# mLSTM stage: broadcasting the negated running maximum to all partitions through a DRAM round trip instead of a TensorE matmul

A Trainium2 kernel in raw Bass, reviewed for correctness before it was run.

## The reference

~~~python
import jax, jax.numpy as jnp
from jax import lax
import numpy as np
D_MODEL = 2048
BATCH = 1
SEQ = 256
DEPTH = 1
A_HEADS = 16
A_HEAD_DIM = 128
A_KV_RANK = 256
IDX_HEADS = 16
IDX_DIM = 64
TOPK_MAX = 256
Q_BLOCK = 128
M_HEADS = 8
M_QK_DIM = 128
M_V_DIM = 256
M_CHUNK = 64
N_GROUPS = 4
EXPERTS_PER_GROUP = 4
N_EXPERTS = N_GROUPS * EXPERTS_PER_GROUP
TOP_K_IN_GROUP = 2
EXPERT_FF = 512
PLE_DIM = 256
LN_EPS = 1e-5
DN_ALPHA = (2 * DEPTH) ** 0.25
DN_BETA = (8 * DEPTH) ** -0.25
_SPLITS = (
    ('a_q', A_HEADS * A_HEAD_DIM),
    ('a_ckv', A_KV_RANK),
    ('i_q', IDX_HEADS * IDX_DIM),
    ('i_k', IDX_DIM),
    ('i_w', IDX_HEADS),
    ('m_q', M_HEADS * M_QK_DIM),
    ('m_k', M_HEADS * M_QK_DIM),
    ('m_v', M_HEADS * M_V_DIM),
    ('m_o', M_HEADS * M_V_DIM),
    ('m_i', M_HEADS),
    ('m_f', M_HEADS),
    ('g_a', D_MODEL),
    ('g_m', D_MODEL),
)
IN_WIDTH = sum(n for _, n in _SPLITS)
kernel_name = 'hybrid_dsa_mlstm_hmoe_deepnorm'
F32 = jnp.float32
def _split_cols(a):
    offs = np.cumsum([n for _, n in _SPLITS])[:-1].tolist()
    return jnp.split(a, offs, axis=-1)
def layer_norm(x, g, b):
    xf = x.astype(F32)
    mu = jnp.mean(xf, -1, keepdims=True)
    var = jnp.mean(jnp.square(xf - mu), -1, keepdims=True)
    return ((xf - mu) * lax.rsqrt(var + LN_EPS) * g.astype(F32) + b.astype(F32)).astype(x.dtype)
def rms_norm(x, g):
    xf = x.astype(F32)
    return (xf * lax.rsqrt(jnp.mean(jnp.square(xf), -1, keepdims=True) + LN_EPS) * g.astype(F32)).astype(x.dtype)
def alibi_slopes(n):
    return jnp.exp2(-8.0 * jnp.arange(1, n + 1, dtype=F32) / n)
def dsa_attention(q, kv, iq, ik, iw):
    B, S = q.shape[0], q.shape[1]
    n_keep = min(TOPK_MAX, S // 4)
    n_blocks = S // Q_BLOCK
    slopes = alibi_slopes(A_HEADS)
    key_pos = jnp.arange(S)
    ikf = ik.astype(F32)
    def block(i):
        t0 = i * Q_BLOCK
        qb = lax.dynamic_slice_in_dim(q, t0, Q_BLOCK, axis=1).astype(F32)
        iqb = lax.dynamic_slice_in_dim(iq, t0, Q_BLOCK, axis=1).astype(F32)
        iwb = lax.dynamic_slice_in_dim(iw, t0, Q_BLOCK, axis=1).astype(F32)
        qpos = t0 + jnp.arange(Q_BLOCK)
        rel = jax.nn.relu(jnp.einsum('bqhd,bsd->bqhs', iqb, ikf) * IDX_DIM ** -0.5)
        score = jnp.einsum('bqh,bqhs->bqs', iwb * IDX_HEADS ** -0.5, rel)
        causal = key_pos[None, :] <= qpos[:, None]
        score = jnp.where(causal[None], score, -jnp.inf)
        _, sel = lax.top_k(score, n_keep)
        kv_sel = jax.vmap(lambda kvb, ib: kvb[ib])(kv, sel).astype(F32)
        k_sel, v_sel = kv_sel[..., :A_HEAD_DIM], kv_sel[..., A_HEAD_DIM:]
        logits = jnp.einsum('bqhd,bqnd->bqhn', qb, k_sel) * A_HEAD_DIM ** -0.5
        dist = (qpos[None, :, None] - sel).astype(F32)
        logits = logits - slopes[None, None, :, None] * dist[:, :, None, :]
        valid = sel <= qpos[None, :, None]
        logits = jnp.where(valid[:, :, None, :], logits, -jnp.inf)
        probs = jax.nn.softmax(logits, axis=-1)
        return jnp.einsum('bqhn,bqnd->bqhd', probs, v_sel).astype(q.dtype)
    out = lax.map(block, jnp.arange(n_blocks))
    return out.transpose(1, 0, 2, 3, 4).reshape(B, S, A_HEADS * A_HEAD_DIM)
def mlstm(q, k, v, i_pre, f_pre):
    B, S, H, dk = q.shape
    dv = v.shape[-1]
    L = M_CHUNK
    nc = S // L
    def chunks(a):
        return a.astype(F32).reshape(B, nc, L, H, -1).transpose(0, 3, 1, 2, 4)
    def gchunks(a):
        return a.astype(F32).reshape(B, nc, L, H).transpose(0, 3, 1, 2)
    qc = chunks(q) * dk ** -0.5
    kc = chunks(k)
    vc = chunks(v)
    li = gchunks(i_pre)
    lf = jax.nn.log_sigmoid(gchunks(f_pre))
    bcum = jnp.cumsum(lf, axis=-1)
    b_last = bcum[..., -1]
    tri = jnp.tril(jnp.ones((L, L), dtype=bool))
    dmat = jnp.where(tri, bcum[..., :, None] - bcum[..., None, :] + li[..., None, :], -jnp.inf)
    w_end = b_last[..., None] - bcum + li
    a_end = jnp.max(w_end, axis=-1)
    kw = kc * jnp.exp(w_end - a_end[..., None])[..., None]
    def step(carry, xs):
        C, n, m = carry
        q_c, kw_c, v_c, a_c, bl_c = xs
        inter_num = jnp.einsum('bhlk,bhkv->bhlv', q_c, C)
        inter_den = jnp.einsum('bhlk,bhk->bhl', q_c, n)
        m_new = jnp.maximum(bl_c + m, a_c)
        decay = jnp.exp(bl_c + m - m_new)
        scale = jnp.exp(a_c - m_new)
        C_new = decay[..., None, None] * C + scale[..., None, None] * jnp.einsum('bhlk,bhlv->bhkv', kw_c, v_c)
        n_new = decay[..., None] * n + scale[..., None] * jnp.sum(kw_c, axis=-2)
        return (C_new, n_new, m_new), (inter_num, inter_den, m)
    init = (jnp.zeros((B, H, dk, dv), F32), jnp.zeros((B, H, dk), F32), jnp.zeros((B, H), F32))
    xs = (jnp.moveaxis(qc, 2, 0), jnp.moveaxis(kw, 2, 0), jnp.moveaxis(vc, 2, 0),
          jnp.moveaxis(a_end, 2, 0), jnp.moveaxis(b_last, 2, 0))
    _, (inter_num, inter_den, m_prev) = lax.scan(step, init, xs)
    inter_num = jnp.moveaxis(inter_num, 0, 2)
    inter_den = jnp.moveaxis(inter_den, 0, 2)
    m_prev = jnp.moveaxis(m_prev, 0, -1)
    inter_log = bcum + m_prev[..., None]
    m_row = jnp.maximum(inter_log, jnp.max(dmat, axis=-1))
    inter_w = jnp.exp(inter_log - m_row)
    intra_w = jnp.exp(dmat - m_row[..., None]) * jnp.einsum('bhcjk,bhcsk->bhcjs', qc, kc)
    num = inter_w[..., None] * inter_num + jnp.einsum('bhcjs,bhcsv->bhcjv', intra_w, vc)
    den = inter_w * inter_den + jnp.sum(intra_w, axis=-1)
    h = num / jnp.maximum(jnp.abs(den), jnp.exp(-m_row))[..., None]
    return h.transpose(0, 2, 3, 1, 4).reshape(B, S, H * dv)
def hier_moe(x, w_grp, b_grp, w_exp, b_exp, w_gate, w_up, w_down):
    B, S, D = x.shape
    xt = x.reshape(-1, D)
    xf = xt.astype(F32)
    grp_prob = jax.nn.softmax(xf @ w_grp.astype(F32) + b_grp.astype(F32), axis=-1)
    g_p, g_idx = lax.top_k(grp_prob, 1)
    exp_logits = (xf @ w_exp.astype(F32) + b_exp.astype(F32)).reshape(-1, N_GROUPS, EXPERTS_PER_GROUP)
    in_grp = jnp.take_along_axis(exp_logits, g_idx[:, :, None], axis=1)[:, 0]
    e_prob = jax.nn.softmax(in_grp, axis=-1)
    e_p, e_idx = lax.top_k(e_prob, TOP_K_IN_GROUP)
    e_p = e_p / jnp.sum(e_p, axis=-1, keepdims=True)
    w_in_grp = jnp.einsum('tk,tke->te', e_p, jax.nn.one_hot(e_idx, EXPERTS_PER_GROUP, dtype=F32))
    combine = (g_p[:, :, None] * jax.nn.one_hot(g_idx[:, 0], N_GROUPS, dtype=F32)[:, :, None]
               * w_in_grp[:, None, :]).reshape(-1, N_EXPERTS)
    hg = jnp.einsum('td,edf->tef', xt, w_gate)
    hu = jnp.einsum('td,edf->tef', xt, w_up)
    h = jax.nn.silu(hg) * hu * combine[:, :, None].astype(hg.dtype)
    return jnp.einsum('tef,efd->td', h, w_down).reshape(B, S, D)
def setup_inputs(seed: int = 0) -> dict:
    key = jax.random.key(seed)
    ks = jax.random.split(key, 24)
    def w(k, shape, fan_in, scale=1.0):
        return jax.random.normal(k, shape, F32) * (scale * fan_in ** -0.5)
    def noise(k, shape, s):
        return jax.random.normal(k, shape, F32) * s
    return {
        'x': jax.random.normal(ks[0], (BATCH, SEQ, D_MODEL), F32),
        'p': jax.random.normal(ks[1], (DEPTH, BATCH, SEQ, PLE_DIM), F32),
        'w_in': w(ks[2], (DEPTH, D_MODEL, IN_WIDTH), D_MODEL),
        'kv_norm': 1.0 + noise(ks[3], (DEPTH, A_KV_RANK), 0.02),
        'w_ukv': w(ks[4], (DEPTH, A_KV_RANK, 2 * A_HEAD_DIM), A_KV_RANK),
        'm_i_bias': noise(ks[5], (DEPTH, M_HEADS), 0.1),
        'm_f_bias': 3.0 + noise(ks[6], (DEPTH, M_HEADS), 0.5),
        'w_proj_a': w(ks[7], (DEPTH, A_HEADS * A_HEAD_DIM, D_MODEL), A_HEADS * A_HEAD_DIM),
        'w_proj_m': w(ks[8], (DEPTH, M_HEADS * M_V_DIM, D_MODEL), M_HEADS * M_V_DIM),
        'w_out': w(ks[9], (DEPTH, D_MODEL, D_MODEL), D_MODEL, DN_BETA),
        'ln1_g': 1.0 + noise(ks[10], (DEPTH, D_MODEL), 0.02),
        'ln1_b': noise(ks[11], (DEPTH, D_MODEL), 0.02),
        'w_grp': w(ks[12], (DEPTH, D_MODEL, N_GROUPS), D_MODEL),
        'b_grp': noise(ks[13], (DEPTH, N_GROUPS), 0.01),
        'w_exp': w(ks[14], (DEPTH, D_MODEL, N_EXPERTS), D_MODEL),
        'b_exp': noise(ks[15], (DEPTH, N_EXPERTS), 0.01),
        'w_gate': w(ks[16], (DEPTH, N_EXPERTS, D_MODEL, EXPERT_FF), D_MODEL),
        'w_up': w(ks[17], (DEPTH, N_EXPERTS, D_MODEL, EXPERT_FF), D_MODEL),
        'w_down': w(ks[18], (DEPTH, N_EXPERTS, EXPERT_FF, D_MODEL), EXPERT_FF, DN_BETA),
        'w_ple': w(ks[19], (DEPTH, PLE_DIM, D_MODEL), PLE_DIM, DN_BETA),
        'w_ple_gate': w(ks[20], (DEPTH, D_MODEL, D_MODEL), D_MODEL),
        'ln2_g': 1.0 + noise(ks[21], (DEPTH, D_MODEL), 0.02),
        'ln2_b': noise(ks[22], (DEPTH, D_MODEL), 0.02),
    }
def reference(x, p, w_in, kv_norm, w_ukv, m_i_bias, m_f_bias, w_proj_a, w_proj_m, w_out, ln1_g, ln1_b,
              w_grp, b_grp, w_exp, b_exp, w_gate, w_up, w_down, w_ple, w_ple_gate, ln2_g, ln2_b):
    B, S, _ = x.shape
    h = x
    for l in range(DEPTH):
        (a_q, a_ckv, i_q, i_k, i_w, m_q, m_k, m_v, m_o, m_i, m_f, g_a, g_m) = _split_cols(h @ w_in[l])
        kv = rms_norm(a_ckv, kv_norm[l]) @ w_ukv[l]
        y_a = dsa_attention(a_q.reshape(B, S, A_HEADS, A_HEAD_DIM), kv,
                            i_q.reshape(B, S, IDX_HEADS, IDX_DIM), i_k, i_w)
        y_m = mlstm(m_q.reshape(B, S, M_HEADS, M_QK_DIM), m_k.reshape(B, S, M_HEADS, M_QK_DIM),
                    m_v.reshape(B, S, M_HEADS, M_V_DIM), m_i + m_i_bias[l], m_f + m_f_bias[l])
        y_m = (y_m * jax.nn.sigmoid(m_o.astype(F32))).astype(h.dtype)
        mix = jax.nn.sigmoid(g_a) * (y_a @ w_proj_a[l]) + jax.nn.sigmoid(g_m) * (y_m @ w_proj_m[l])
        h = layer_norm(DN_ALPHA * h + mix @ w_out[l], ln1_g[l], ln1_b[l])
        ff = hier_moe(h, w_grp[l], b_grp[l], w_exp[l], b_exp[l], w_gate[l], w_up[l], w_down[l])
        ple = (p[l] @ w_ple[l]) * jax.nn.sigmoid(h @ w_ple_gate[l])
        h = layer_norm(DN_ALPHA * h + ff + ple, ln2_g[l], ln2_b[l])
    return h
_drawn_inputs = setup_inputs
def setup_inputs(seed=0):
    import zlib
    import numpy as np
    out = dict(_drawn_inputs(seed))
    spreads = {}
    factors = {'kv_norm': 8.0,
     'b_grp': 26.759,
     'b_exp': 32.25,
     'ln2_g': 7.636,
     'ln2_b': 7.802,
     'm_i_bias': 3.492}
    for name, (base, spread) in spreads.items():
        noise = np.random.default_rng([zlib.crc32(name.encode()), seed]).standard_normal(out[name].shape)
        drawn = base * np.exp(spread * noise) if base else spread * noise
        out[name] = __import__('jax').numpy.asarray(drawn.astype(out[name].dtype))
    for name, factor in factors.items():
        out[name] = (out[name] * factor).astype(out[name].dtype)
    return out
~~~

## The kernel before

This version passed the check below.

Parts that the change does not touch are left out, as marked.

~~~python
from contextlib import ExitStack
import concourse.bass as bass
from concourse import mybir
F32 = mybir.dt.float32
F32R = mybir.dt.float32r
I32 = mybir.dt.int32
ALU = mybir.AluOpType
ACT = mybir.ActivationFunctionType
AX = mybir.AxisListType.X
P = 128
NT = 2
TOK = NT * P
D = 2048
KT = D // P
NC = 512
HEADS, DH = 16, 128
RANK = 256
IH, ID = 16, 64
MH, MQ, MV = 8, 128, 256
GROUPS, EPG, FF = 4, 4, 512
NE = GROUPS * EPG
PLE = 256
EPS = 1e-5
ALPHA = 2.0 ** 0.25
NEG = -1.0e30
PAD = -2.0e38
TAKEN = -3.0e38
C_Q, C_IDX, C_MQ, C_MV, C_MO, C_IF, C_GA = 0, 2048, 3408, 5456, 7504, 9552, 9568
C_GM = C_GA + D
IDX_W = C_MQ - C_IDX
LAST_W = IDX_W - 2 * NC
T_IDX, T_MQ, T_Q, T_MV, T_MO, T_MIX, T_OUT, T_END = 0, 3, 7, 11, 15, 19, 35, 39
CAP = P // 2
NP = NE // 2
CHUNKS = 4
UP_SLOTS, DOWN_SLOTS = 8, 4
RING, EARLY = 8, 1
TURN_BANKS = (4, 5, 0, 1)
ORDER = (("up", 0), ("up", 1)) + sum(((("down", n), ("up", n + 2)) for n in range(NP - 2)), ()) + (("down", NP - 2),
                                                                                              ("down", NP - 1))
SLOTS_OF = {"up": UP_SLOTS, "down": DOWN_SLOTS}
CHUNKS_IN = (("up", 1, 4), ("up", 2, 2), ("up", 2, 5), ("up", 3, 2), ("up", 3, 5), ("up", 4, 2), ("up", 4, 5),
             ("up", 5, 2), ("up", 5, 5), ("up", 6, 2), ("up", 6, 5), ("down", 5, 1), ("up", 7, 2), ("up", 7, 5),
             ("down", 6, 1))
SPLIT_FROM = 9
CHUNK_OF = {at: i for i, at in enumerate(CHUNKS_IN)}
# ... lines 47 to 52 left out
LOADS = []
# ... lines 54 to 58 left out
LOAD_AT = {load: m for m, load in enumerate(LOADS)}
N_LOADS = len(LOADS)
PAIR_LOADS = 2 * (UP_SLOTS + DOWN_SLOTS)
def turn_bank(n):
    return 2 * (n % 2) if n else 4
SCATTERS = [(n, c) for n in range(NP) for c in range(CHUNKS)]
SCATTER_AT = {s: i for i, s in enumerate(SCATTERS)}
G_X, G_MQ, G_Q, G_YM, G_MIX = 0, 8, 16, 24, 32
PE_PARTS = ((0, 0), (0, 1), (0, 2), (0, 3), (1, 0), (1, 1))
DVE_PARTS = ((1, 2), (1, 3))
NORM_ORDER = (("gain", 0, 0), ("gain", 0, 1), ("gain", 0, 2), ("gain", 1, 2), ("gain", 0, 3), ("gain", 1, 0), ("end", 1, 2),
              ("gain", 1, 1), ("gain", 1, 3), ("end", 1, 3))
GAIN_AT = {(a, c): i for i, (a, c) in enumerate(o[1:] for o in NORM_ORDER if o[0] == "gain")}
OUT_ORDER = (("pe", 0), ("pe", 1), ("pe", 2), ("dve", 0), ("pe", 3), ("pe", 4), ("dve", 1), ("pe", 5))
SLOT_CREDIT = 4
RING_CREDIT = 8
HALVES = 8
# ... lines 76 to 84 left out
def build(nc, x, p, w_in, kv_norm, w_ukv, m_i_bias, m_f_bias, w_proj_a, w_proj_m, w_out, ln1_g, ln1_b,
          w_grp, b_grp, w_exp, b_exp, w_gate, w_up, w_down, w_ple, w_ple_gate, ln2_g, ln2_b, out):
    with ExitStack() as ctx:
# ... lines 88 to 91 left out
        def sem(name):
            return ctx.enter_context(nc.semaphore(name))
        W32 = at("w_ring", [4, 4, NC], 0)
        WH = at("w_hi", [4, 2, NC], 32768, F32R)
        WL = at("w_lo", [4, 2, NC], 49152, F32R)
        RW = at("moe_ring", [RING, D], 0)
        Z0, Z1, Z2, Z3 = 65536, 98304, 131072, 163840
        Z4 = Z3 + 33024
        ZC = Z4 + 8192
        ZS = ZC + 4096
        xTh = at("xT_hi", [KT, TOK], Z0, F32R)
        xTl = at("xT_lo", [KT, TOK], Z0 + 16384, F32R)
        EW = at("ple_early", [EARLY, D], Z0 + 16384)
# ... lines 105 to 123 left out
        ln2b = at("ln2_b_rows", [D], Z1 + 8192)
        hT = at("h1T", [KT, TOK], Z1 + 16384)
        hTh = at("h1T_hi", [KT, TOK], Z2, F32R)
        hTl = at("h1T_lo", [KT, TOK], Z2 + 16384, F32R)
        GH = at("gate_hi", [2, D], Z1 + 16384, F32R)
        ZR = at("z_rows", [NT, D], Z1 + 16384)
        RL0 = at("gate_lo", [RING, D], 0, F32R)
        P1 = at("idx_proj", [NT, 1488], Z2)
        iqT = at("iqT", [8, TOK], Z2 + 11904)
        ikT = at("ikT", [TOK], Z2 + 20096)
        kvn = at("kvn", [NT, RANK], Z2 + 21120)
        kvT = at("kvnT", [2, TOK], Z2 + 23168)
        wukv = at("wukv", [2, 2 * DH], Z2 + 25216)
        kvg = at("kv_norm_rows", [RANK], Z2 + 27264)
        RL = at("relu_scores", [2, NC], Z2 + 28288)
        tokq = at("q_rows", [NT, D], Z2)
        aqT = at("aqT", [HEADS, TOK], Z2 + 16384)
        LG = at("logits", [8, TOK], Z2)
        PT = at("probsT", [2, 8 * P], Z2 + 8192)
        YM = at("ym", [NT, D], Z2 + 16384)
        MIX = at("mix", [NT, D], Z2)
        wple = at("wple", [2, D], Z3)
        h1h = at("h1_hi", [NT, KT, P], Z2, F32R)
        h1l = at("h1_lo", [NT, KT, P], Z2 + 16384, F32R)
        XS = at("x_rows", [NT, D], Z3)
        mv = at("mv", [NT, MH, MV + 1], Z3)
        mqT = at("mqT", [MH, TOK], Z3 + 16448)
        mkT = at("mkT", [MH, TOK], Z3 + 24640)
        ymTh = at("ymT_hi", [KT, TOK], Z3, F32R)
        ymTl = at("ymT_lo", [KT, TOK], Z3 + 16384, F32R)
        RES = at("res", [NT, D], Z3 + 16384)
        xg = at("xg", [KT, EPG * CAP], Z3)
        SC = at("idx_scores", [NT, TOK], Z4)
        MK = at("key_mask", [NT, TOK], Z4 + 2048)
        kT = at("kT", [TOK], Z4 + 4096)
        V = at("v", [NT, DH], Z4 + 5120)
        DI = at("distance", [NT, TOK], Z4 + 6144)
        ex = at("mlstm_exp", [384], Z4 + 3072)
        wt = at("mlstm_wT", [384], Z4 + 4608)
        sg = at("gate_sig", [2, NT, NC], Z4)
# ... lines 164 to 168 left out
        psg = at("ple_sig", [NT, NC], Z4 + 4096)
        ident = at("ident", [P], ZC)
        identR = at("ident_r", [P], ZC + 512, F32R)
        ones = at("ones", [P], ZC + 1024)
        upper = at("upper", [P], ZC + 1536)
        CM = at("causalT", [TOK], ZC + 2048)
        negG = at("neg_running_max", [TOK], ZC + 3072)
        dg = at("rstd_diagonal", [NT, P], ZC + 2048)
        small = at("small", [768], ZS)
# ... lines 178 to 183 left out
        mx, rs, ri = tiny(8), tiny(8), tiny(8)
        ift, bif, ut, en = tiny(32), tiny(16), tiny(16), tiny(16)
        dn, rdn = tiny(2), tiny(2)
        bnst, mv2 = tiny(48), tiny(4)
# ... lines 188 to 195 left out
        B = [ctx.enter_context(nc.psum_tensor(f"bank{i}", [P, NC], F32)) for i in range(8)]
# ... lines 197 to 203 left out
        x_in, small_in = [sem(f"x_in{n}") for n in range(4)], sem("small_in")
        first_in = sem("first_half_in")
        dve, dve_over, act, pool = sem("dve_link"), sem("dve_link_overflow"), sem("act_link"), sem("pool_link")
        idx_evac = sem("idx_evac")
        idx_T, idx_Tc = sem("idx_T"), sem("idx_T_copied")
        rms_ss, rms_r, kvn_ready = sem("rms_sumsq"), sem("rms_rstd"), sem("kvn_ready")
        kv_T, kv_Tc, kv_mm, kv_c = sem("kv_T"), sem("kv_T_copied"), sem("kv_mm"), sem("kv_copied")
        sc_mm, sc_relu, sc_used = sem("sc_mm"), sem("sc_relu"), sem("sc_used")
        sc_masked, topk_done = sem("sc_masked"), sem("topk_done")
        lg_bias, lg_mm, lg_read, lg_max, lg_exp = sem("lg_bias"), sem("lg_mm"), sem("lg_read"), sem("lg_max"), sem("lg_exp")
        pr_norm, pt_T, pt_c, pv_mm, pv_hi, pv_lo = (sem("pr_norm"), sem("pt_T"), sem("pt_copied"), sem("pv_mm"),
                                                    sem("pv_hi"), sem("pv_lo"))
        if_in, if_tok, if_T = sem("if_in"), sem("if_tok"), sem("if_T")
        row_act, row_dve, row_T, row_Tc = sem("row_act"), sem("row_dve"), sem("row_T"), sem("row_T_copied")
        ml_qk, ml_x, ml_exp, ml_w, ml_num, ml_out = (sem("ml_qk"), sem("ml_x"), sem("ml_exp"), sem("ml_w"),
                                                     sem("ml_num"), sem("ml_out"))
        mix_a, mix_ready = sem("mix_a"), sem("mix_ready")
        combined, g_act, g_dve = sem("combined"), sem("gathered_act"), sem("gathered_dve")
        x2_in, ln_in, var_ready, rstd_ready = sem("x2_in"), sem("ln_in"), sem("var_ready"), sem("rstd_ready")
        nrm_g, nrm_done = sem("norm_gained"), sem("norm_done")
        n2_diag, n2_mm, n2_out = sem("norm_diagonal"), sem("norm_mm"), sem("norm_out")
        z_ready, z_T, hT_act, hT_dve, rows_scaled = (sem("z_ready"), sem("z_T"), sem("hT_act"), sem("hT_dve"),
                                                     sem("rows_scaled"))
        wr_zero, r_part = sem("wr_zero"), sem("r_part")
        h1_hi, h1_lo, res_gain, res_ready = sem("h1_hi"), sem("h1_lo"), sem("res_gain"), sem("res_ready")
        ple_in, pT_mm, pT_c, pp_mm, pp_c = sem("ple_in"), sem("pT_mm"), sem("pT_copied"), sem("pp_mm"), sem("pp_copied")
        split_hi, split_lo = sem("turned_or_gate_hi"), sem("turned_or_gate_lo")
        z_moved = sem("z_rows_moved")
        ple_sig, ple_done, ple_ev = sem("ple_sig"), sem("ple_done"), sem("ple_evac")
        early_in, early_used = [sem(f"early_in{s}") for s in range(EARLY)], sem("early_used")
        r_in, r_row, r_mm, r_exp, r_log = sem("r_in"), sem("r_row"), sem("r_mm"), sem("r_exp"), sem("r_log")
        r_one, r_took, r_cum, r_all, iota_ready = sem("r_one"), sem("r_took"), sem("r_cum"), sem("r_all"), sem("iota_ready")
        ring_in, ring_used = [sem(f"ring_in{s}") for s in range(RING)], sem("ring_used")
        sel_ready, selT_mm, selT_c = sem("sel_ready"), sem("selT_mm"), sem("selT_copied")
        g_mm = sem("g_mm")
        e_sig, e_gate, e_hid, e_T, e_Tc = sem("e_sig"), sem("e_gate"), sem("e_hid"), sem("e_T"), sem("e_T_copied")
        y_hi, y_lo, y_mm, y_add = sem("y_hi"), sem("y_lo"), sem("y_mm"), sem("y_add")
# ... lines 241 to 251 left out
        def _(sp):
# ... lines 253 to 322 left out
            sp.wait_ge(ple_done, 4)
            sp.dma_start(ln2g[:], ln2_g[0:1, :].to_broadcast([P, D])).then_inc(ln2_in, 16)
            sp.dma_start(ln2b[:], ln2_b[0:1, :].to_broadcast([P, D])).then_inc(ln2_in, 16)
            sp.wait_ge(r_all, 1)
            over = sp.value_load(flag[0:1, 0:1], min_val=0, max_val=1)
# ... lines 328 to 351 left out
                a, c = (PE_PARTS if who == "pe" else DVE_PARTS)[k]
                sp.dma_start(out[0, a * P:a * P + P, c * NC:c * NC + NC], RES[:, a, c * NC:c * NC + NC]).then_inc(out_done, 16)
            sp.wait_ge(out_done, 16 * 8)
        @block.gpsimd
        def _(pl):
            link = Link(pl, pool)
            g = nc.gpsimd
            def tri(t, op, base, pattern, cm, fill):
                link(g.affine_select(out=t, in_=t, compare_op=op, fill=fill, base=base, pattern=pattern,
                                     channel_multiplier=cm))
            link(g.memset(ident[:], 0.0))
            g.affine_select(out=ident[:], in_=ident[:], compare_op=ALU.not_equal, fill=1.0, base=0,
                            pattern=[[-1, P]], channel_multiplier=1).then_inc(ident_ready, 1)
            link(g.memset(ones[:], 1.0))
            link(g.memset(upper[:], 1.0))
            tri(upper[:], ALU.is_ge, 0, [[1, P]], -1, 0.0)
            link(g.memset(CM[:], 0.0))
            tri(CM[:, 0:P], ALU.is_ge, 0, [[1, P]], -1, NEG)
            link(g.memset(negG[:], 0.0))
            link(g.memset(mhalf, -0.5))
            g.iota(DI[:], pattern=[[-P, NT], [1, TOK]], base=0, channel_multiplier=-1,
                   allow_small_or_imprecise_dtypes=True).then_inc(const_ready, 1)
            pl.wait_ge(rms_ss, 1)
            g.tensor_tensor(rstd, rstd, mhalf, ALU.pow).then_inc(rms_r, 1)
            pl.wait_ge(sc_used, 2 * IH)
            for a in range(NT):
                w = P * (a + 1)
                g.affine_select(out=SC[:, a, 0:w], in_=SC[:, a, 0:w], compare_op=ALU.is_ge, fill=NEG, base=a * P,
                                pattern=[[-1, w]], channel_multiplier=1).then_inc(sc_masked, 1)
            pl.wait_ge(topk_done, 1)
            for a in range(NT):
                w = P * (a + 1)
                link(g.affine_select(out=MK[:, a, 0:w], in_=MK[:, a, 0:w], compare_op=ALU.is_ge, fill=NEG, base=a * P,
                                     pattern=[[-1, w]], channel_multiplier=1))
            pl.wait_ge(tp_free[0], G_YM // 2)
            pl.wait_ge(tp_free[1], G_YM // 2)
            for u in range(8):
# ... lines 389 to 396 left out
                g.tensor_tensor(LG[:, q:q + 4, 0:w], LG[:, q:q + 4, 0:w],
                                MK[:, a, 0:w].unsqueeze(1).to_broadcast([P, 4, w]), ALU.add).then_inc(lg_bias, 1)
            def deviation(n):
                pl.wait_ge(var_ready, n)
# ... lines 401 to 410 left out
        def _(pe):
# ... lines 412 to 433 left out
            def turn(g0, src, r, banks=2):
# ... lines 435 to 437 left out
                for k in range(4):
                    c = (4 * k4 + k) * P
                    last = nc.tensor.transpose(B[4 + r % banks][:, k * P:k * P + P], src[:, a, c:c + P], ident[:])
                last.then_inc(tp_ready, 1)
            def turned(g0):
# ... lines 443 to 448 left out
            def x_turn(q):
                pe.wait_ge(x_in[q], 16)
                for a in range(NT):
# ... lines 452 to 454 left out
                    for k in range(4):
                        c = (4 * q + k) * P
                        last = nc.tensor.transpose(B[4 + n % 4][:, k * P:k * P + P], XS[:, a, c:c + P], ident[:])
                    last.then_inc(tp_ready, 1)
            def x_turned(q):
# ... lines 460 to 466 left out
            for n in range(20):
                nc.tensor.transpose(B[7][:, 0:P], ident[:], ident[:])
            x_turn(0)
            x_turned(0)
# ... lines 471 to 473 left out
            def idx_turn(n):
# ... lines 475 to 478 left out
                if n < 4:
                    a, r = n // 2, n % 2
                    for k in range(4):
                        c = RANK + (4 * r + k) * P
                        last = nc.tensor.transpose(B[4 + r][:, k * P:k * P + P], P1[:, a, c:c + P], ident[:])
                else:
                    for a in range(NT):
                        last = nc.tensor.transpose(B[6][:, a * P:a * P + P], P1[:, a, 1360:1488], ident[:])
                last.then_inc(idx_T, 1)
            def latent_turn():
                pe.wait_ge(kvn_ready, 1)
                for k in range(2):
                    for a in range(NT):
                        last = nc.tensor.transpose(B[7][:, (2 * k + a) * P:(2 * k + a + 1) * P],
                                                   kvn[:, a, k * P:k * P + P], ident[:])
                last.then_inc(kv_T, 1)
            def keys_values():
# ... lines 496 to 534 left out
            def after(h):
                if h == 0:
                    pe.wait_ge(if_tok, 1)
                    for gate in range(2):
                        for a in range(NT):
                            last = nc.tensor.transpose(B[7][0:MH, gate * TOK + a * P:gate * TOK + a * P + P],
                                                       ift[:, 16 * a + 8 * gate:16 * a + 8 * gate + 8], ident[:])
                    last.then_inc(if_T, 1)
            dense(T_Q + 2, xTh, xTl, after=after)
            def after(h):
                if h == 6:
                    pe.wait_ge(row_dve, 4)
                    for a in range(NT):
                        nc.tensor.transpose(B[6][:, 8 * a:8 * a + 8], rows[0:MH, 7, a * P:a * P + P], ident[0:MH, 0:MH])
                        last = nc.tensor.transpose(B[6][:, 16 + 8 * a:24 + 8 * a], rows[0:MH, 11, a * P:a * P + P],
                                                   ident[0:MH, 0:MH])
                    last.then_inc(row_T, 1)
            dense(T_Q + 3, xTh, xTl, after=after)
# ... lines 553 to 572 left out
            def probs_turn(u):
# ... lines 574 to 578 left out
                for st in range(u // 4 + 1):
                    for k in range(4):
                        last = nc.tensor.transpose(B[6 + st][:, k * P:k * P + P],
                                                   LG[:, 4 * (u % 2) + k, st * P:st * P + P], ident[:])
                    last.then_inc(pt_T, 1)
            def values(u):
# ... lines 585 to 591 left out
                def after(h):
                    if h < 2:
                        logits(2 * b + h)
                    if h in (4, 5):
                        probs_turn(2 * b + h - 4)
                    if h in (5, 6):
                        values(2 * b + h - 5)
                return after
            dense(T_MV + 2, xTh, xTl, after=attend(0))
            dense(T_MV + 3, xTh, xTl, after=attend(1))
            dense(T_MO, xTh, xTl, after=attend(2))
            dense(T_MO + 1, xTh, xTl, after=attend(3))
            def head_scores(h):
                if h:
                    pe.wait_ge(ml_w, h)
                else:
                    pe.wait_ge(bank_free[0], T_MO // 2 + 2)
                    pe.wait_ge(pv_lo, 8)
                mm(B[4][:, 0:TOK], ident[:, h:h + 1].to_broadcast([P, P]), negG[:], start=True, stop=True)
                mm(B[5][:, 0:TOK], mkT[:, h, 0:P], mqT[:, h, :], start=True, stop=True)
                mm(B[5][:, TOK:TOK + P], mkT[:, h, P:TOK], mqT[:, h, P:TOK], start=True, stop=True).then_inc(ml_qk, 1)
            def head_values(h):
                pe.wait_ge(ml_w, h + 1)
                if h:
                    pe.wait_ge(ml_out, h)
                else:
                    pe.wait_ge(pt_c, probs_turned(8))
                mm(B[6][:, 0:MV + 1], wt[:, 0:P], mv[:, 0, h, :], start=True, stop=True)
                mm(B[7][:, 0:MV + 1], wt[:, P:TOK], mv[:, 0, h, :], start=True, stop=False)
                mm(B[7][:, 0:MV + 1], wt[:, TOK:384], mv[:, 1, h, :], start=False, stop=True).then_inc(ml_num, 1)
            def recurrent(first):
                def after(h):
                    n = first + h
                    if n >= 3 and (n - 3) % 2 == 0 and (n - 3) // 2 < MH:
                        head_values((n - 3) // 2)
                    if n >= 0 and n % 2 == 0 and n // 2 < MH:
                        head_scores(n // 2)
                return after
# ... lines 630 to 633 left out
            def after(h):
                if h == 0:
                    pe.wait_ge(ml_out, MH)
                if h < 7:
                    turn(G_YM, YM, h)
# ... lines 639 to 652 left out
            def mix_turn(n):
# ... lines 654 to 658 left out
                for k in range(4):
                    c = (4 * k4 + k) * P
                    last = nc.tensor.transpose(B[4 + n % 2][:, k * P:k * P + P], MIX[:, a, c:c + P], ident[:])
                last.then_inc(tp_ready, 1)
            dense(T_MIX + 15, ymTh, ymTl, after=lambda h: mix_turn(h - 1) if 1 <= h < 7 else None)
# ... lines 664 to 672 left out
            def after(h):
                if h == 0:
                    pe.wait_ge(ple_in, 32)
                    for k in range(2):
                        for a in range(NT):
                            last = nc.tensor.transpose(B[6][:, (2 * k + a) * P:(2 * k + a + 1) * P],
                                                       pin[:, a, k * P:k * P + P], ident[:])
                    last.then_inc(pT_mm, 1)
            dense(T_OUT + 3, mixTh, mixTl, after=after)
# ... lines 682 to 689 left out
            def row_turn(i):
# ... lines 691 to 696 left out
                for kk in range(2):
                    for a in range(NT):
                        z = RES[:, a, :].rearrange("p (q t) -> p t q", t=KT)
                        c = kk * TOK + a * P
                        last = nc.tensor.transpose(B[TURN_BANKS[i % 4]][:, c:c + P], z[:, 2 * i + kk, :], ident[:])
                last.then_inc(z_T, 1)
            def router():
# ... lines 704 to 922 left out
            def last_scatter():
                m = SCATTER_AT[7, 3]
                pe.wait_ge(y_lo, CHUNKS * NP)
                for a in range(NT):
# ... lines 927 to 929 left out
                    mm(B[6 + a][:, :], s, ygl[:, 3, :], start=False, stop=False)
                    mm(B[6 + a][:, :], ident[:], RES[:, a, 3 * NC:4 * NC], start=False, stop=True).then_inc(y_mm, 1)
            last_scatter()
            pe.wait_ge(r_all, 1)
# ... lines 934 to 986 left out
        def _(ac):
# ... lines 988 to 1020 left out
            def before(h):
                if h == 0:
                    ac.dma_start(bif[:, 0:8], m_i_bias[0:1, :].to_broadcast([P, MH])).then_inc(small_in, 16)
                if h == 1:
                    ac.dma_start(bif[:, 8:16], m_f_bias[0:1, :].to_broadcast([P, MH])).then_inc(small_in, 16)
                if h == 2:
                    ac.dma_start(wukv[:], w_ukv[0].rearrange("(k p) n -> p k n", p=P)).then_inc(small_in, 16)
                if h == 3:
                    ac.dma_start(kvg[:], kv_norm[0:1, :].to_broadcast([P, RANK])).then_inc(small_in, 16)
                if h == 4:
                    ac.dma_start(brt[:, 0:4], b_grp[0:1, :].to_broadcast([P, 4])).then_inc(small_in, 16)
                if h == 5:
                    ac.dma_start(brt[:, 4:20], b_exp[0:1, :].to_broadcast([P, NE])).then_inc(small_in, 16)
                    ac.dma_start(wif[:], w_in[0].rearrange("(t p) n -> p t n", p=P)[:, :, C_IF:C_IF + 16]).then_inc(if_in, 16)
            split(T_IDX + 1, before=before)
# ... lines 1036 to 1062 left out
                    fn(kT[:], B[6][:, 0:TOK], ACT.Copy).then_inc(kv_c, 1)
                    fn(V[:], B[7][:, 0:TOK].rearrange("p (a n) -> p a n", a=2), ACT.Copy).then_inc(kv_c, 1)
            split(T_MQ + 1, before=before)
            split(T_MQ + 2, before=lambda h: relu(h))
            split(T_MQ + 3, before=lambda h: relu(8 + h))
            split(T_Q)
            def mq_turned(r):
                turned(G_MQ, lambda k, a: (mqT if k < 8 else mkT)[:, k % 8:k % 8 + 4, a * P:a * P + P], r, False)
            split(T_Q + 1, before=lambda h: mq_turned(h - 4) if h >= 4 else None)
            split(T_Q + 2, before=lambda h: mq_turned(h + 4) if h < 4 else None)
            def before(h):
                if h == 2:
                    ac.wait_ge(row_dve, 1)
                    link(fn(rows[0:MH, 3, :], rows[0:MH, 2, :], ACT.Exp, scale=-1.0))
                    fn(rows[0:MH, 4, :], rows[0:MH, 3, :], ACT.Ln, bias=1.0).then_inc(row_act, 1)
                if h == 6:
                    ac.wait_ge(row_dve, 3)
                    fn(rows[0:MH, 11, :], rows[0:MH, 10, :], ACT.Exp, scale=-1.0).then_inc(row_dve, 1)
            split(T_Q + 3, before=before)
            split(T_MV)
            def q_turned(r):
                turned(G_Q, lambda k, a: aqT[:, k:k + 4, a * P:a * P + P], r, False)
            split(T_MV + 1, before=lambda h: q_turned(h - 4) if h >= 4 else None)
            def exps(u):
                w = P * (u // 4 + 1)
                ac.wait_ge(lg_max, u + 1)
                for h in range(4 * (u % 2), 4 * (u % 2) + 4):
                    fn(LG[:, h, 0:w], LG[:, h, 0:w], ACT.Exp, bias=mx[:, h:h + 1],
                       accum_out=rs[:, h:h + 1]).then_inc(lg_exp, 1)
            def probs_copy(u):
                for st in range(u // 4 + 1):
                    ac.wait_ge(pt_T, probs_turned(u) + st + 1)
                    fn(PT[:, st, (u % 2) * NC:(u % 2) * NC + NC], B[6 + st][:, :], ACT.Copy).then_inc(pt_c, 1)
            def values_hi(u):
                ac.wait_ge(pv_mm, u + 1)
                k, a = 4 * (u % 4), u // 4
                fn(yaTh[:, k:k + 4, a * P:a * P + P], four(4 + u % 2), ACT.Copy).then_inc(pv_hi, 1)
            def o_gate(j):
                product(T_MO + j)
                b = 2 * ((T_MO + j) % 2)
                for a in range(NT):
                    last = fn(YM[:, a, j * NC:j * NC + NC], B[b + a][:, :], ACT.Sigmoid)
                last.then_inc(bank_free[(T_MO + j) % 2], 1)
            def attend(b):
                def before(h):
                    if h < 4 and b == 0:
                        q_turned(h + 4)
                    if b and h < 2:
                        probs_copy(2 * b - 2 + h)
                    if b and h in (1, 2):
                        values_hi(2 * b - 3 + h)
                    if b < 4 and h in (5, 6):
                        exps(2 * b + h - 5)
                    if b == 3 and h == 7:
                        o_gate(0)
                return before
            split(T_MV + 2, before=attend(0))
            split(T_MV + 3, before=attend(1))
            split(T_MO, before=attend(2))
            split(T_MO + 1, before=attend(3))
            def head_exp(h):
                ac.wait_ge(ml_x, h + 1)
                fn(ex[:], ex[:], ACT.Exp).then_inc(ml_exp, 1)
            def recurrent(first, j):
                def before(h):
                    n = first + h
                    if n >= 4 and n % 2 == 0 and (n - 4) // 2 < MH:
                        head_exp((n - 4) // 2)
                    if h == 3:
# ... lines 1132 to 1151 left out
            def before(h):
                if h == 0:
                    ac.wait_ge(ml_out, MH)
                if h == 3:
                    gate_sig(0, 0)
# ... lines 1157 to 1176 left out
            def before(h):
                if h < 3:
                    mix_turned(h + 3)
                if h == 4:
                    product(T_MIX + 15)
                    ac.dma_start(RES[:], x[0].rearrange("(a p) k -> p a k", p=P)).then_inc(x2_in, 16)
                    ac.dma_start(lng[:], ln1_g[0:1, :].to_broadcast([P, D])).then_inc(ln_in, 16)
                    ac.dma_start(lnb[:], ln1_b[0:1, :].to_broadcast([P, D])).then_inc(ln_in, 16)
                    ac.dma_start(lgc, ln1_g[0].rearrange("(q t) -> q t", t=KT)).then_inc(ln_in, 16)
                    ac.dma_start(lbc, ln1_b[0].rearrange("(q t) -> q t", t=KT)).then_inc(ln_in, 16)
# ... lines 1187 to 1348 left out
            def rows_normed():
                for a in range(NT):
                    ac.wait_ge(rstd_ready, 2 + a)
                    fn(dg[:, a, :], ident[:], ACT.Identity, scale=rstd[:, a:a + 1]).then_inc(n2_diag, 1)
                for j, (a, c) in enumerate(PE_PARTS):
                    ac.wait_ge(n2_mm, j + 1)
# ... lines 1355 to 1382 left out
        def _(dv):
# ... lines 1384 to 1432 left out
            def before(h):
# ... lines 1434 to 1446 left out
                if h == 4:
# ... lines 1448 to 1451 left out
                    v.tensor_scalar(rstd, rstd, 1.0 / RANK, EPS, ALU.mult, ALU.add).then_inc(rms_ss, 1)
                    v.tensor_copy(identR[:], ident[:]).then_inc(identr_ready, 1)
                    v.memset(SC[:], 0.0).then_inc(idx_evac, 1)
                if h == 6:
# ... lines 1456 to 1512 left out
            R = [rows[0:MH, r, :] for r in range(13)]
# ... lines 1514 to 1521 left out
            def before(h):
                if h == 0:
                    dv.wait_ge(if_T, 1)
                    dv.wait_ge(tp_free[0], G_Q // 2)
                    dv.wait_ge(tp_free[1], G_Q // 2)
                    link(v.tensor_copy(R[0], B[7][0:MH, 0:TOK]))
                    link(v.tensor_copy(R[1], B[7][0:MH, TOK:2 * TOK]))
                    link(v.memset(R[12], 1.0))
                    stt(out=R[2], in0=R[1], scalar=-1.0, in1=R[1], op0=ALU.mult, op1=ALU.max).then_inc(row_dve, 1)
                if h == 3:
                    q_rows(2)
                if h == 4:
                    dv.wait_ge(row_act, 1)
                    link(stt(out=R[5], in0=R[1], scalar=0.0, in1=R[4], op0=ALU.min, op1=ALU.subtract))
                    link(v.tensor_tensor_scan(R[6], R[12], R[5], 0.0, ALU.mult, ALU.add))
                if h == 5:
                    link(v.tensor_tensor(R[7], R[0], R[6], ALU.subtract))
                    link(v.tensor_tensor_scan(R[8], R[7], R[7], 0.0, ALU.max, ALU.max))
                    v.tensor_scalar(negG[0:MH, :], R[8], -1.0, None, ALU.mult).then_inc(row_dve, 1)
                    v.tensor_tensor(R[10], R[6], R[8], ALU.add).then_inc(row_dve, 1)
            split(T_Q + 3, before=before)
            def before(h):
                if h == 2:
                    dv.wait_ge(row_T, 1)
                    link(v.tensor_copy(ut, B[6][:, 0:16]))
                    v.tensor_copy(en, B[6][:, 16:32]).then_inc(row_Tc, 1)
                if h == 3:
# ... lines 1549 to 1557 left out
            def read_logits(u):
                w, q = P * (u // 4 + 1), 4 * (u % 2)
                dv.wait_ge(lg_bias, u + 1)
                for j in range(2):
                    n = 2 * u + j
                    dv.wait_ge(lg_mm, n + 1)
                    lg = LG[:, q + 2 * j:q + 2 * j + 2, 0:w]
                    stt(out=lg, in0=B[4 + j][:, 0:2 * w].rearrange("p (h n) -> p h n", h=2),
                        scalar=DH ** -0.5, in1=lg, op0=ALU.mult, op1=ALU.add).then_inc(lg_read, 1)
                dv.wait_ge(lg_read, 2 * u + 2)
                v.tensor_reduce(mx[:, q:q + 4], LG[:, q:q + 4, 0:w], AX, ALU.max, negate=True).then_inc(lg_max, 1)
            def probs(u):
                w, q = P * (u // 4 + 1), 4 * (u % 2)
                dv.wait_ge(lg_exp, 4 * u + 4)
                link(v.reciprocal(ri[:, q:q + 4], rs[:, q:q + 4]))
                v.tensor_tensor(LG[:, q:q + 4, 0:w], LG[:, q:q + 4, 0:w], ri[:, q:q + 4].unsqueeze(2).to_broadcast([P, 4, w]),
                                ALU.mult).then_inc(pr_norm, 1)
            def values_lo(u):
                dv.wait_ge(pv_hi, u + 1)
                k, a = 4 * (u % 4), u // 4
                s = (slice(None), slice(k, k + 4), slice(a * P, a * P + P))
                v.tensor_tensor(yaTl[s], four(4 + u % 2), yaTh[s].bitcast(F32), ALU.subtract).then_inc(pv_lo, 1)
            def attend(b, rows_of):
                def before(h):
                    if b and h in (1, 2):
                        values_lo(2 * b - 3 + h)
                    if h == 3 and rows_of is not None:
                        mv_rows(rows_of)
                    if b < 4 and h in (4, 5):
                        read_logits(2 * b + h - 4)
                    if b < 4 and h in (6, 7):
                        probs(2 * b + h - 6)
                return before
            split(T_MV + 2, before=attend(0, 1))
            split(T_MV + 3, before=attend(1, 2))
            split(T_MO, before=attend(2, 3))
            split(T_MO + 1, before=attend(3, None))
            def head_exponents(h):
                dv.wait_ge(ml_qk, h + 1)
                stt(out=ex[:, 0:TOK], in0=B[4][:, 0:TOK], scalar=ut[:, h:h + 1], in1=CM[:], op0=ALU.add, op1=ALU.add)
                stt(out=ex[:, TOK:384], in0=B[4][:, P:TOK], scalar=ut[:, 8 + h:9 + h], in1=CM[:, 0:P], op0=ALU.add,
                    op1=ALU.add).then_inc(ml_x, 1)
            def head_weights(h):
                dv.wait_ge(ml_exp, h + 1)
                if h:
                    dv.wait_ge(ml_num, h)
                stt(out=wt[:], in0=B[5][:, 0:384], scalar=MQ ** -0.5, in1=ex[:], op0=ALU.mult, op1=ALU.mult).then_inc(ml_w, 1)
            def head_out(h):
                dv.wait_ge(ml_num, h + 1)
                for a in range(NT):
                    b = B[6 + a]
                    link(stt(out=dn[:, a:a + 1], in0=b[:, MV:MV + 1], scalar=-1.0, in1=en[:, 8 * a + h:8 * a + h + 1],
                             op0=ALU.mult, op1=ALU.max))
                    link(v.tensor_tensor(dn[:, a:a + 1], dn[:, a:a + 1], b[:, MV:MV + 1], ALU.max))
                link(v.reciprocal(rdn, dn))
                t = T_MO + h // 2
                dv.wait_ge(bank_free[t % 2], t // 2 + 2)
                for a in range(NT):
                    ym = YM[:, a, h * MV:h * MV + MV]
                    last = stt(out=ym, in0=B[6 + a][:, 0:MV], scalar=rdn[:, a:a + 1], in1=ym, op0=ALU.mult, op1=ALU.mult)
                last.then_inc(ml_out, 1)
            def recurrent(first):
                def before(h):
                    n = first + h
                    if first < 0:
                        attend(4, None)(h)
                    if n >= 4 and n % 2 == 0 and (n - 4) // 2 < MH:
                        head_exponents((n - 4) // 2)
                    if n >= 7 and n % 2 == 1 and (n - 7) // 2 < MH:
                        head_out((n - 7) // 2)
                    if n >= 5 and n % 2 == 1 and (n - 5) // 2 < MH:
                        head_weights((n - 5) // 2)
                return before
# ... lines 1631 to 1673 left out
            def res_part(j):
# ... lines 1675 to 1678 left out
                for a in range(NT):
                    r = RES[:, a, NC * j:NC * j + NC]
                    last = stt(out=r, in0=r, scalar=ALPHA, in1=B[2 * (t % 2) + a][:, :], op0=ALU.mult, op1=ALU.add)
                last.then_inc(bank_free[t % 2], 1)
                dv.wait_ge(bank_free[t % 2], t // 2 + 2)
# ... lines 1684 to 1700 left out
            split(T_OUT + 3, before=at_three(res_part, 2))
            link(v.tensor_reduce(fold, ident.rearrange("p (j c) -> p c j", j=4), AX, ALU.add))
            res_part(3)
            mean, var = (mv2.rearrange("p (a n) -> p a n", n=2)[:, :, k] for k in range(2))
# ... lines 1705 to 2017 left out
_INS = ['x', 'p', 'w_in', 'kv_norm', 'w_ukv', 'm_i_bias', 'm_f_bias', 'w_proj_a', 'w_proj_m', 'w_out', 'ln1_g', 'ln1_b',
        'w_grp', 'b_grp', 'w_exp', 'b_exp', 'w_gate', 'w_up', 'w_down', 'w_ple', 'w_ple_gate', 'ln2_g', 'ln2_b']
_OUTS = [((1, 256, 2048), 'float32')]
def kernel(**inputs):
# ... lines 2022 to 2027 left out
    for name in _INS:
        a = _np.ascontiguousarray(inputs[name])
        arrays[f"in_{name}_dram"] = a
        args.append(nc.dram_tensor(f"in_{name}_dram", a.shape, _mybir.dt.from_np(a.dtype), kind="ExternalInput").ap())
    for i, (shape, dtype) in enumerate(_OUTS):
        dt = _mybir.dt.from_np(_np.dtype(dtype))
        args.append(nc.dram_tensor(f"out_{i}_dram", shape, dt, kind="ExternalOutput").ap())
# ... lines 2035 to 2038 left out
~~~

## The change

The per-head row of negated running maxima lives on 8 partitions and is needed on all 128. Instead of broadcasting it with one fp32 matmul per head into bank 4, the kernel stores the 8×256 block once into row 0 of `out`. It then loads it back with a partition-broadcast DMA into `NB`, which takes over the dead logits space. VectorE builds the exponents from SBUF, TensorE loses eight matmuls, and the wait for the q·k scores moves to where those scores are read.

~~~diff
--- before.py
+++ after.py
@@ -138,8 +138,9 @@
         RL = at("relu_scores", [2, NC], Z2 + 28288)
         tokq = at("q_rows", [NT, D], Z2)
         aqT = at("aqT", [HEADS, TOK], Z2 + 16384)
         LG = at("logits", [8, TOK], Z2)
+        NB = at("neg_max_rows", [MH, TOK], Z2)
         PT = at("probsT", [2, 8 * P], Z2 + 8192)
         YM = at("ym", [NT, D], Z2 + 16384)
         MIX = at("mix", [NT, D], Z2)
         wple = at("wple", [2, D], Z3)
@@ -218,8 +219,9 @@
         ml_qk, ml_x, ml_exp, ml_w, ml_num, ml_out = (sem("ml_qk"), sem("ml_x"), sem("ml_exp"), sem("ml_w"),
                                                      sem("ml_num"), sem("ml_out"))
         mix_a, mix_ready = sem("mix_a"), sem("mix_ready")
         combined, g_act, g_dve = sem("combined"), sem("gathered_act"), sem("gathered_dve")
+        max_out, max_in = sem("neg_max_stored"), sem("neg_max_landed")
         x2_in, ln_in, var_ready, rstd_ready = sem("x2_in"), sem("ln_in"), sem("var_ready"), sem("rstd_ready")
         nrm_g, nrm_done = sem("norm_gained"), sem("norm_done")
         n2_diag, n2_mm, n2_out = sem("norm_diagonal"), sem("norm_mm"), sem("norm_out")
         z_ready, z_T, hT_act, hT_dve, rows_scaled = (sem("z_ready"), sem("z_T"), sem("hT_act"), sem("hT_dve"),
@@ -366,9 +368,8 @@
             link(g.memset(upper[:], 1.0))
             tri(upper[:], ALU.is_ge, 0, [[1, P]], -1, 0.0)
             link(g.memset(CM[:], 0.0))
             tri(CM[:, 0:P], ALU.is_ge, 0, [[1, P]], -1, NEG)
-            link(g.memset(negG[:], 0.0))
             link(g.memset(mhalf, -0.5))
             g.iota(DI[:], pattern=[[-P, NT], [1, TOK]], base=0, channel_multiplier=-1,
                    allow_small_or_imprecise_dtypes=True).then_inc(const_ready, 1)
             pl.wait_ge(rms_ss, 1)
@@ -606,9 +607,8 @@
                     pe.wait_ge(ml_w, h)
                 else:
                     pe.wait_ge(bank_free[0], T_MO // 2 + 2)
                     pe.wait_ge(pv_lo, 8)
-                mm(B[4][:, 0:TOK], ident[:, h:h + 1].to_broadcast([P, P]), negG[:], start=True, stop=True)
                 mm(B[5][:, 0:TOK], mkT[:, h, 0:P], mqT[:, h, :], start=True, stop=True)
                 mm(B[5][:, TOK:TOK + P], mkT[:, h, P:TOK], mqT[:, h, P:TOK], start=True, stop=True).then_inc(ml_qk, 1)
             def head_values(h):
                 pe.wait_ge(ml_w, h + 1)
@@ -1077,8 +1077,9 @@
                     fn(rows[0:MH, 4, :], rows[0:MH, 3, :], ACT.Ln, bias=1.0).then_inc(row_act, 1)
                 if h == 6:
                     ac.wait_ge(row_dve, 3)
                     fn(rows[0:MH, 11, :], rows[0:MH, 10, :], ACT.Exp, scale=-1.0).then_inc(row_dve, 1)
+                    ac.dma_start(out[0, 0, :].rearrange("(h t) -> h t", h=MH), negG[0:MH, :]).then_inc(max_out, 16)
             split(T_Q + 3, before=before)
             split(T_MV)
             def q_turned(r):
                 turned(G_Q, lambda k, a: aqT[:, k:k + 4, a * P:a * P + P], r, False)
@@ -1108,8 +1109,12 @@
                     if h < 4 and b == 0:
                         q_turned(h + 4)
                     if b and h < 2:
                         probs_copy(2 * b - 2 + h)
+                    if b == 4 and h == 1:
+                        ac.wait_ge(max_out, 16)
+                        ac.dma_start(NB[:].rearrange("p h t -> p (h t)"),
+                                     out[0, 0:1, :].to_broadcast([P, D])).then_inc(max_in, 16)
                     if b and h in (1, 2):
                         values_hi(2 * b - 3 + h)
                     if b < 4 and h in (5, 6):
                         exps(2 * b + h - 5)
@@ -1592,14 +1597,15 @@
             split(T_MV + 3, before=attend(1, 2))
             split(T_MO, before=attend(2, 3))
             split(T_MO + 1, before=attend(3, None))
             def head_exponents(h):
-                dv.wait_ge(ml_qk, h + 1)
-                stt(out=ex[:, 0:TOK], in0=B[4][:, 0:TOK], scalar=ut[:, h:h + 1], in1=CM[:], op0=ALU.add, op1=ALU.add)
-                stt(out=ex[:, TOK:384], in0=B[4][:, P:TOK], scalar=ut[:, 8 + h:9 + h], in1=CM[:, 0:P], op0=ALU.add,
+                dv.wait_ge(max_in, 16)
+                stt(out=ex[:, 0:TOK], in0=NB[:, h, :], scalar=ut[:, h:h + 1], in1=CM[:], op0=ALU.add, op1=ALU.add)
+                stt(out=ex[:, TOK:384], in0=NB[:, h, P:TOK], scalar=ut[:, 8 + h:9 + h], in1=CM[:, 0:P], op0=ALU.add,
                     op1=ALU.add).then_inc(ml_x, 1)
             def head_weights(h):
                 dv.wait_ge(ml_exp, h + 1)
+                dv.wait_ge(ml_qk, h + 1)
                 if h:
                     dv.wait_ge(ml_num, h)
                 stt(out=wt[:], in0=B[5][:, 0:384], scalar=MQ ** -0.5, in1=ex[:], op0=ALU.mult, op1=ALU.mult).then_inc(ml_w, 1)
             def head_out(h):
~~~

## The check

The check is the build for the chip, then a run in the instruction-level simulator with its race detector on. The run must end, and the outputs must be finite and agree with the reference within bounds. The ways it can end:

A. it passes
B. a data race: two accesses to the same memory (SBUF, PSUM or DRAM) that nothing orders, a PSUM bank conflict among them
C. a semaphore race: a wait that different increments can meet, or an increment or clear that is not ordered with a wait and can change what the wait sees
D. deadlock or hang: instructions wait on each other for ever, whether the build finds the cycle, the simulator stops, or the run times out
E. NaN or inf turns up in an output or on the way
F. wrong values: finite, but they differ from the reference by more than the check allows
G. a read of memory that was never written or still holds another tile's data, or an access out of bounds
H. the build refuses the kernel: no space, an operand or instruction that the hardware rules do not allow, or a check of the builder such as low-precision accumulation
I. the chip stops the program with an error

## The review, before the run

**Store of `negG`.** VectorE increments `row_dve` to 1 for `R[2]`, 2 for `negG` and 3 for `R[10]`. ScalarE runs `ac.wait_ge(row_dve, 3)` before its Exp and issues the store afterwards. The fourth increment is ScalarE's own, so only VectorE increments can meet the wait. Shapes agree: `negG[0:MH, :]` is [8, 256] and row 0 is 2048 = 8·256 floats. With the matmul gone, only partitions 0 to 7 of `negG` are read, so dropping its memset leaves no unwritten read.

**Round trip through `out`.** The load is issued by ScalarE after `ac.wait_ge(max_out, 16)`, the full count of the only store on that semaphore. All 2048 floats read were written. The final stores to `out` follow from RES, far downstream of the `max_in` wait on VectorE, so neither DRAM access meets them unordered.

**`NB` over `LG`.** `NB` is 8·256·4 = 8192 bytes at Z2, exactly `LG`; `PT` starts at Z2+8192. The load is issued at b = 4, h = 1, after `probs_copy(7)` in the same function. That copy waits for both `pt_T` increments of unit 7, the last PE reads of `LG`. Unit 6 was transposed earlier. Those transposes need VectorE's `pr_norm`, which follows the `lg_exp`, `lg_read` and `lg_bias` waits, so the ScalarE, VectorE and GpSimd accesses are ordered too.

`MIX` reuses Z2 later. The gate buffer `sg` overlaps `ex` and `wt`, and ScalarE waits `ml_out, MH` before its first gate. The first `MIX` write should therefore follow the last `NB` read; the writing lines are not shown.

**`ex` and `wt` over `MK`, `kT`, `V`.** `head_exponents(0)` no longer waits for PE's first scores. `ex` covers Z4+3072 to Z4+4608, the second half of `MK` and the first half of `kT`. VectorE has already waited `lg_bias` 8 and `lg_mm` 16 in `read_logits(7)`, so those reads are finished. `wt` covers the rest of `kT` and all of `V`. `head_weights(0)` now waits `ml_qk` 1, which PE signals after `values(7)` in its own order.

**Banks.** Bank 5 is written by `head_scores(h)` after `ml_w` h and read after `dv.wait_ge(ml_qk, h + 1)`. Bank 4 is idle during the heads. The `YM` turns that next use it start after `ml_out` 8.

**Least trusted place: `ex` from one head to the next.** Formerly `head_exponents(h+1)` waited `ml_qk` h+2, which PE raised only after `ml_w` h+1. A semaphore chain thus ordered `head_weights(h)` reading `ex` before the next write. Now the wait is only `max_in`, already satisfied, and VectorE program order alone remains.

This is a write after a read on one in-order engine, with the weight split's work between them. The Trainium skill (VectorE: DVE Perf Modes) reports stale data for a same-engine read after write, and says the next operation starts after the pipe drains. An older instruction's read should not see a later write. ScalarE's in-place Exp is ordered by `ml_exp` before `head_weights`. A detector that demands a semaphore even here would report a race.

**Deadlock.** `max_in` needs ScalarE at T_MO+2, h = 1, and PE's `probs_turn(7)` in T_MO+1. Neither needs anything VectorE does after `head_exponents(0)`. `ml_x`, `ml_exp`, `ml_w` and `ml_num` keep one increment per head.

**Build.** The broadcast source matches the form of `ln2_g[0:1, :].to_broadcast([P, D])`. `NB`, `CM` and `ut` start at partition 0. Two more semaphores bring the visible total to about 121, plus those on hidden lines.

**Numerics.** The identity matmul copied fp32 values, and the DMA copies the same bits. `NB[:, h, :]` is head h's row, the layout the matmul produced.

Chances: A 68, B 19, C 2, D 2, E 1, F 2, G 2, H 3, I 1.

Forecast: A

## The result

The version failed with a data race.

~~~text
RaceCondition: Single-core race (core 0)
WRITE(mlstm_exp_113) without proper synchronization with prior op READ(mlstm_exp_113) which is DVE instruction #333, but this WRITE is only synchronized with DVE instructions through #331.
Prior Instruction I-12551 : DVE TensorScalarPtr wait:S[ml_qk]>=1 out=[dt.float32@mlstm_wT_114_set:[[384, 128], [1, 384]]] in=[dt.float32@bank5_set:[[512, 128], [1, 384]], 0.08838834764831845, dt.float32@mlstm_exp_113_set:[[384, 128], [1, 384]]] op0=AluOpType.mult reverse0=False op1=AluOpType.mult reverse1=False apply_transpose=False is_tensor_scalar_addr=False is_scalar_tensor_tensor=True is_tensor_tensor_scan=False negate_second_output=False  update:S[ml_w]++1
Current Instruction I-12555 : DVE TensorScalarPtr wait:S[neg_max_landed]>=16 out=[dt.float32@mlstm_exp_113_set:[[384, 128], [1, 256]]] in=[dt.float32@neg_max_rows_93_set+256:[[2048, 128], [1, 256]], dt.float32@small_129_set+119:[[768, 128], [1, 1]], dt.float32@causalT_126_set:[[256, 128], [1, 256]]] op0=AluOpType.add reverse0=False op1=AluOpType.add reverse1=False apply_transpose=False is_tensor_scalar_addr=False is_scalar_tensor_tensor=True is_tensor_tensor_scan=False negate_second_output=False 
~~~

## The repair

A later version passed the same check. Against the failing version:

~~~diff
--- before.py
+++ after.py
@@ -1593,18 +1593,20 @@
                     if b < 4 and h in (6, 7):
                         probs(2 * b + h - 6)
                 return before
             split(T_MV + 2, before=attend(0, 1))
             split(T_MV + 3, before=attend(1, 2))
             split(T_MO, before=attend(2, 3))
             split(T_MO + 1, before=attend(3, None))
             def head_exponents(h):
                 dv.wait_ge(max_in, 16)
+                if h:
+                    dv.wait_ge(ml_w, h)
                 stt(out=ex[:, 0:TOK], in0=NB[:, h, :], scalar=ut[:, h:h + 1], in1=CM[:], op0=ALU.add, op1=ALU.add)
                 stt(out=ex[:, TOK:384], in0=NB[:, h, P:TOK], scalar=ut[:, 8 + h:9 + h], in1=CM[:, 0:P], op0=ALU.add,
                     op1=ALU.add).then_inc(ml_x, 1)
             def head_weights(h):
                 dv.wait_ge(ml_exp, h + 1)
                 dv.wait_ge(ml_qk, h + 1)
                 if h:
                     dv.wait_ge(ml_num, h)
                 stt(out=wt[:], in0=B[5][:, 0:384], scalar=MQ ** -0.5, in1=ex[:], op0=ALU.mult, op1=ALU.mult).then_inc(ml_w, 1)
~~~

## Why

**The fault.** `ex` is one scratch buffer that every head writes and reads again. VectorE writes it in `head_exponents(h)`, ScalarE rewrites it in place in `head_exp(h)`, and VectorE reads it in `head_weights(h)`. After the change, nothing in the printed lines orders the read for one head before the write for the next, apart from VectorE's program order.

**The two accesses.** The prior instruction writes `mlstm_wT`, reads `bank5` and `mlstm_exp`, carries `wait:S[ml_qk]>=1` and raises `ml_w`. Since `head_weights(h)` waits for `ml_qk` at `h + 1`, this is head 0. The current instruction reads `neg_max_rows` at offset 256. `NB` has 256 floats per head, so this is the first `stt` of `head_exponents(1)`, which writes 256 of the 384 columns of `ex`.

In `recurrent`, `head_exponents(0)` falls at n = 4, `head_weights(0)` at n = 5 and `head_exponents(1)` at n = 6. The two accesses therefore come in the intended order, but no semaphore carries it.

**What ordered them before.** The old `head_exponents(1)` waited for `ml_qk` at 2. TensorE raises `ml_qk` to 2 at the end of `head_scores(1)`, which starts with `pe.wait_ge(ml_w, h)`, that is `ml_w` at 1. `head_weights(0)` raises `ml_w` to 1 on completion. So that one wait did two jobs: it showed that banks 4 and 5 were written, and it brought VectorE proof, by way of TensorE, that its own read of `ex` had ended.

**What the change did.** The bank 4 matmul went away, and `ml_qk` moved to `head_weights`, where bank 5 is read. That serves the bank, but drops the second job. The replacement, `dv.wait_ge(max_in, 16)`, is met once for all heads and says nothing about `ml_w`. The message states the result: the prior read is DVE instruction #333, and the write is synchronised only through #331. In the printed lines heads 2 to 7 have the same gap, because `head_weights(h-1)` falls at n = 2h + 3 and `head_exponents(h)` at n = 2h + 4.

**The repair.** It adds two lines to `head_exponents`:

`if h:`
`dv.wait_ge(ml_w, h)`

In the printed lines only `head_weights` raises `ml_w`, once per head, so the value h means that the read by head h − 1 has completed. Both writes of `ex` follow the wait. It cannot deadlock, because `head_weights(h-1)` comes earlier in VectorE's program. Head 0 has no earlier head and needs no wait.

This is a real order between the read and the write, resting on a completion increment, and not merely a way to quiet the detector. It restores directly what the old wait gave by way of TensorE. The printed difference has no other line, and that version passed.

**What has nothing to do with it.** The repaired version keeps the store of `negG` to `out`, the broadcast load, `NB` over `LG`, the dropped memset and the `ml_qk` wait in `head_weights`, and it passes. What mattered was that the wait left `head_exponents` with nothing to order `ex` in its place.

**Not settled.** The evidence does not show which instruction is #331. The run stopped at head 1, so the races of later heads are inferred from the printed code and were not run.

## On a chip

Not settled, and harm looks doubtful: the skill page "VectorE: DVE Perf Modes" measures stale data for a read after a write on the same engine without a semaphore, but reports nothing measured for a write after a read, as here. The page also says that the drain is no data-visibility fence and that an instruction that is not held starts earlier, so it gives no guarantee either. No chip run is shown.

## The review in hindsight

The review found the exact place and cause but chose another letter. Under "Least trusted place" it wrote that a semaphore chain "ordered `head_weights(h)` reading `ex` before the next write" and that now "VectorE program order alone remains". That is the fault the tool reported.

The step that went wrong is "An older instruction's read should not see a later write." It answers whether silicon would corrupt the data, and it was used to forecast a check whose race detector asks whether anything orders the accesses. The review even added that a detector demanding a semaphore "would report a race", and left B at 19.

The skill text was also used too generously. The review took from it that the next operation starts after the drain, while the same page says the drain is no data-visibility fence and that an instruction that is not held starts earlier.

The printed code held a hint. `rdn`, another VectorE scratch, is read by the multiply that raises `ml_out`. It is written again only after a wait for `ml_num`, which TensorE raises after `pe.wait_ge(ml_out, h)`. There too a write after a read on one engine rides on a semaphore chain.

The other checks agree with the repaired run: the DRAM round trip, `NB` over `LG`, the banks and the absence of deadlock all stood unchanged.

## What to carry to other kernels

When a wait is moved or removed, list everything it ordered, including what it proved by way of another engine, and not only the operand it seems to guard. For each scratch buffer used again on every trip, name the wait or explicit drain that orders the last read before the next write, even when both are on one engine. In this run the race detector did not accept program order on VectorE for a write after a read, and the version with a wait on the reader's own completion increment passed.
